# A change to a kernel

A Trainium2 kernel in Tile for eight cores. Each change is traced through the code before it is run; then its result is given, and at the end why.

## The inputs

From the reference program:

~~~python
D_MODEL = 1024
BATCH = 1
SEQ = 1024
DEPTH = 1
CHUNK = 64
D_MIX = D_MODEL
N_MIXERS = 4
GROUP_W = D_MIX // N_MIXERS
POOL_CH = GROUP_W
POOL_WINDOWS = (2, 4, 8, 16)
POOL_GROUPS = len(POOL_WINDOWS)
POOL_GROUP_CH = POOL_CH // POOL_GROUPS
SGU_CH = GROUP_W
SGU_HEADS = 4
SGU_HEAD_CH = SGU_CH // SGU_HEADS
SGU_BLOCK = 128
SCONV_CH = GROUP_W
SCONV_WIDTH = 3
SSD_INNER = GROUP_W
SSD_HEADDIM = 64
SSD_HEADS = SSD_INNER // SSD_HEADDIM
SSD_GROUPS = 2
SSD_STATE = 128
SSD_CONV = 4
SSD_CHUNK = CHUNK
SSD_BC = SSD_GROUPS * SSD_STATE
SSD_CONV_CH = SSD_INNER + 2 * SSD_BC
IN_COLS = POOL_CH + 2 * SGU_CH + 3 * SCONV_CH + 2 * SSD_INNER + 2 * SSD_BC + SSD_HEADS
D_FF = ((8 * D_MODEL + 3 * 256 - 1) // (3 * 256)) * 256
EPS = 1e-6
kernel_name = 'hybrid_parallel_head_group_streaming_encoder'
_first_inputs = setup_float32
_narrow_inputs = setup_float32
~~~

The reference program's inputs, by name, type and shape, before any split over the cores:

~~~text
x: bfloat16 [1, 1024, 1024]
norm_mix_g: bfloat16 [1, 1024]
w_in: bfloat16 [1, 1024, 2564]
pool_w: bfloat16 [1, 4, 64, 64]
pool_b: bfloat16 [1, 256]
pool_scale: bfloat16 [1, 256]
sgu_ln_g: bfloat16 [1, 256]
sgu_ln_b: bfloat16 [1, 256]
sgu_w: bfloat16 [1, 4, 128, 128]
sgu_b: bfloat16 [1, 4, 128]
sconv_w: bfloat16 [1, 3, 256]
ssd_conv_w: bfloat16 [1, 4, 768]
ssd_conv_b: bfloat16 [1, 768]
ssd_dt_bias: bfloat16 [1, 4]
ssd_a_log: bfloat16 [1, 4]
ssd_d: bfloat16 [1, 4]
ssd_norm_g: bfloat16 [1, 256]
w_out: bfloat16 [1, 1024, 1024]
norm_ffn_g: bfloat16 [1, 1024]
w_gate: bfloat16 [1, 1024, 2816]
w_up: bfloat16 [1, 1024, 2816]
w_down: bfloat16 [1, 2816, 1024]
final_norm_g: bfloat16 [1024]
~~~

## The kernel

This version passes the check below.

~~~python
import numpy as np
import ml_dtypes
from concourse import bass, mybir
BF = mybir.dt.bfloat16
F32 = mybir.dt.float32
ACT = mybir.ActivationFunctionType
OP = mybir.AluOpType
AX = mybir.AxisListType
EPS = 1e-6
FF = 352
FT = ((0, 128), (128, 256), (256, 352))
def input_shard_spec():
    mesh = ("core_a", "core_b", "hbm")
    return {
        "w_gate": (None, None, mesh),
        "w_up": (None, None, mesh),
        "w_down": (None, mesh, None),
    }
def _tables():
    band = np.zeros((8, 144, 4, 128), np.float32)
    for p in range(8):
        for g, win in enumerate((2, 4, 8, 16)):
            for l in range(128):
                cnt = min(p * 128 + l + 1, win)
                for j in range(win):
                    t = 16 + l - j
                    if p == 0 and t < 16:
                        continue
                    band[p, t, g, l] += 1.0 / cnt
                band[p, 16 + l, g, l] -= 1.0
    tab = np.zeros((8, 80), np.float32)
    for p in range(8):
        for q in range(8):
            for r in range(8):
                if q < r < p:
                    tab[p, q * 8 + r] = 1.0
            tab[p, 64 + q] = 0.0 if q < p else -1e30
        tab[p, 72] = 1.0 if p > 0 else 0.0
    blk = np.kron(np.eye(16, dtype=np.float32), np.ones((8, 8), np.float32))
    return blk, band.astype(ml_dtypes.bfloat16), tab
def kernel(tc, ins, outs):
    nc = tc.nc
    out = outs[0]
    pe, act, dve, pool, sp = nc.tensor, nc.scalar, nc.vector, nc.gpsimd, nc.sync
    G8 = [list(range(8))]
    blk_np, band_np, tab_np = _tables()
    blk_d = nc.inline_tensor(blk_np, name="blk_tab")
    band_d = nc.inline_tensor(band_np, name="band_tab")
    tab_d = nc.inline_tensor(tab_np, name="core_tab")
    from contextlib import ExitStack
    es = ExitStack()
    with es:
        cst = es.enter_context(tc.sbuf_pool(name="cst", bufs=1))
        wk = es.enter_context(tc.sbuf_pool(name="wk", bufs=1))
        psA = es.enter_context(tc.psum_pool(name="psA", bufs=4))
        psS = es.enter_context(tc.psum_pool(name="psS", bufs=2))
        psH = es.enter_context(tc.psum_pool(name="psH", bufs=2))
        def st(shape, dt, name):
            return wk.tile(shape, dt, name=name)
        def bank(name="bank"):
            return psA.tile([128, 512], F32, name=name, tag="bank")
        def sbank(name="sbank", dt=F32):
            return psS.tile([128, 512 if dt == F32 else 1024], dt, name=name, tag="sbank")
        w_in = ins["w_in"]
        def wcols(name, lo, hi, eng):
            t = cst.tile([128, 8, hi - lo], BF, name=name)
            eng.dma_start(out=t[:], in_=w_in[0, :, lo:hi].rearrange("(k p) c -> p k c", p=128))
            return t
        ag = st([128, 8, 132], F32, "ag")
        ag0 = [st([128, 8, 8, 16], BF, f"ag0_{h}") for h in range(2)]
        agc = [None] + [st([128, 8, 8, 32], BF, f"agc{c}") for c in range(1, 4)]
        rec = [st([128, 8, 128], BF, f"rec{m}") for m in range(8)]
        og = st([128, 8, 1024], BF, "og")
        cc = es.enter_context(tc.collective(
            replica_groups=G8, sems=22,
            shared_outs=[t[:] for t in [ag] + ag0 + agc[1:] + rec + [og]]))
        sems = list(cc.sems)
        es.enter_context(tc.manual_schedule())
        def bcast(dst, src, sem, **kw):
            inc = cc.remote_dma_broadcast_einops(dst, src, remote_sem=sem, **kw)
            cc.wait_inc(sem, inc, acquire=[dst])
        def gate(dma, on):
            tc.add_manual_dep(dma.ins, on.ins.name,
                              mybir.DependencyInfo(mybir.DependencyClass.Sync, mybir.DependencyReason.DATA),
                              reason="gate")
        warm = cst.tile([128, 512], BF, name="warm")
        dve.memset(warm[:], 0.0)
        pid = sp.partition_id()
        wS = cst.tile([128, 8, 772], BF, name="wS", tag="wS")
        w_in_r = w_in[0, :, :].rearrange("(k p) c -> p k c", p=128)
        act.dma_start(out=wS[:, 0:4, 512:772], in_=w_in_r[:, 0:4, 2304:2564])
        prmA = cst.tile([32, 128], BF, name="prmA")
        act.dma_start(out=prmA[0:8, :], in_=ins["norm_mix_g"][0, :].rearrange("(k p) -> k p", p=128))
        act.dma_start(out=prmA[8:32, :], in_=ins["ssd_conv_w"][0, :, :].rearrange("t (j p) -> (t j) p", p=128))
        act.preload_act_table_set("natural_log_exp_and_others")
        x_in = ins["x"]
        xo = st([128, 1024], BF, "xo")
        sp.dma_start(out=xo[:], in_=x_in[0, bass.ds(pid * 128, 128), :])
        xh = st([16, 1024], BF, "xh")
        sp.dma_start(out=xh[:], in_=x_in[0, bass.ds(((pid + 7) % 8) * 128 + 112, 16), :])
        tab = cst.tile([128, 80], F32, name="tab")
        sp.dma_start(out=tab[:], in_=tab_d[bass.ds(pid, 1), :].partition_broadcast(128))
        sp.dma_start(out=wS[:, 4:8, 512:772], in_=w_in_r[:, 4:8, 2304:2564])
        sp.dma_start(out=wS[:, :, 256:512], in_=w_in_r[:, :, 2048:2304])
        sp.dma_start(out=wS[:, :, 0:256], in_=w_in_r[:, :, 1792:2048])
        cbrow = cst.tile([128, 768], BF, name="cbrow")
        dve.memset(cbrow[:], 0.0)
        sp.dma_start(out=cbrow[0:1, :], in_=ins["ssd_conv_b"][0:1, :])
        wZ = wcols("wZ", 1536, 1792, sp)
        wP = wcols("wP", 0, 256, sp)
        bando = cst.tile([128, 4, 128], BF, name="bando")
        sp.dma_start(out=bando[:], in_=band_d[bass.ds(pid, 1), 16:144, :, :].rearrange("a t g l -> (a t) g l"))
        bandh = cst.tile([128, 4, 128], BF, name="bandh")
        dve.memset(bandh[:], 0.0)
        sp.dma_start(out=bandh[0:16, :, :], in_=band_d[bass.ds(pid, 1), 0:16, :, :].rearrange("a t g l -> (a t) g l"))
        wV = wcols("wV", 512, 768, sp)
        lng = cst.tile([128, 256], BF, name="lng")
        sp.dma_start(out=lng[:], in_=ins["sgu_ln_g"][0:1, :].partition_broadcast(128))
        lnb = cst.tile([128, 256], BF, name="lnb")
        sp.dma_start(out=lnb[:], in_=ins["sgu_ln_b"][0:1, :].partition_broadcast(128))
        sgw = cst.tile([128, 4, 128], BF, name="sgw")
        sp.dma_start(out=sgw[:], in_=ins["sgu_w"][0, :, :, :].rearrange("h i j -> i h j"))
        sgb = cst.tile([128, 128], BF, name="sgb")
        dve.memset(sgb[:], 0.0)
        sp.dma_start(out=sgb[0:4, :], in_=ins["sgu_b"][0, :, :])
        wU = wcols("wU", 256, 512, sp)
        wC = cst.tile([128, 8, 768], BF, name="wC", tag="wC")
        sp.dma_start(out=wC[:, :, 256:512], in_=w_in_r[:, :, 1024:1280])
        idf = cst.tile([128, 128], F32, name="idf")
        pool.memset(idf[:], 1.0)
        pool.affine_select(idf[:], idf[:], pattern=[[-1, 128]], compare_op=OP.is_equal, fill=0.0, base=0, channel_multiplier=1)
        idb = cst.tile([128, 128], BF, name="idb")
        pool.tensor_copy(idb[:], idf[:])
        tri = cst.tile([128, 128], F32, name="tri")
        pool.memset(tri[:], 1.0)
        pool.affine_select(tri[:], tri[:], pattern=[[1, 128]], compare_op=OP.is_ge, fill=0.0, base=0, channel_multiplier=-1)
        selh = cst.tile([128, 4, 64], BF, name="selh")
        pool.memset(selh[:], 1.0)
        pool.affine_select(selh[:], selh[:], pattern=[[-1, 4], [0, 64]], compare_op=OP.is_equal, fill=0.0, base=0, channel_multiplier=1)
        b4 = cst.tile([128, 12], BF, name="b4")
        pool.dma_start(out=b4[:, 0:4], in_=ins["ssd_dt_bias"][0:1, :].partition_broadcast(128))
        pool.dma_start(out=b4[:, 4:8], in_=ins["ssd_a_log"][0:1, :].partition_broadcast(128))
        pool.dma_start(out=b4[:, 8:12], in_=ins["ssd_d"][0:1, :].partition_broadcast(128))
        ones = cst.tile([128, 128], BF, name="ones")
        dve.memset(ones[:], 1.0)
        mhalf = cst.tile([128, 2], F32, name="mhalf")
        dve.memset(mhalf[:], -0.5)
        epsc = cst.tile([128, 1], F32, name="epsc")
        dve.memset(epsc[:], EPS)
        pw = cst.tile([128, 2, 128], BF, name="pw")
        dve.memset(pw[:], 0.0)
        xp = st([128, 2, 2, 128], BF, "xp")
        dve.memset(xp[:], 0.0)
        xph = st([128, 2, 2, 128], BF, "xph")
        dve.memset(xph[:], 0.0)
        vnb = st([128, 2, 2, 128], BF, "vnb")
        dve.memset(vnb[:], 0.0)
        def warm_pe(n, name):
            w = psH.tile([128, 512], F32, name=name, tag="ph")
            for _ in range(n):
                pe.matmul(w[:], warm[:, 0:128], warm[:], start=True, stop=True)
        warm_pe(5, "warm0")
        ppsA = sbank("ppsA", BF)
        pe.transpose(ppsA[:, 0:32], prmA[:], idb[0:32, 0:32])
        warm_pe(7, "warm1")
        prmT = cst.tile([128, 32], F32, name="prmT")
        dve.tensor_copy(prmT[:], ppsA[:, 0:32])
        dgw = cst.tile([128, 24, 128], BF, name="dgw")
        taps = [t * 6 + j for j in (2, 3, 0, 1, 4, 5) for t in range(4)]
        def diag_dve(i):
            dve.tensor_scalar(dgw[:, i, :], idb[:], prmT[:, 8 + i:9 + i], None, OP.mult)
        def diag_act(i):
            act.activation(dgw[:, i, :], idb[:], ACT.Copy, scale=prmT[:, 8 + i:9 + i])
        for i in taps[0:6]:
            pool.tensor_scalar(dgw[:, i, :], idb[:], prmT[:, 8 + i:9 + i], None, OP.mult)
        prmB = cst.tile([20, 128], BF, name="prmB")
        for r, nm in ((0, "norm_ffn_g"), (14, "pool_b"), (16, "pool_scale"), (18, "ssd_norm_g")):
            n = 8 if r == 0 else 2
            pool.dma_start(out=prmB[r:r + n, :], in_=ins[nm][0, :].rearrange("(k p) -> k p", p=128))
        pool.dma_start(out=prmB[8:14, :], in_=ins["sconv_w"][0, :, :].rearrange("t (j p) -> (t j) p", p=128))
        for g in range(4):
            o = (g % 2) * 64
            pool.dma_start(out=pw[o:o + 64, g // 2, o:o + 64], in_=ins["pool_w"][0, g, :, :])
        sqj = st([128, 1024], BF, "sqj")
        sqk = st([128, 512], BF, "sqk")
        ss = st([128, 2], F32, "ss")
        ssh = st([16, 2], F32, "ssh")
        act.activation(sqj[:, 0:512], xo[:, 0:512], ACT.Square, scale=1.0 / 32.0, accum_out=ss[:, 0:1])
        dve.scalar_tensor_tensor(sqk[:], xo[:, 512:1024], 1.0 / 1024.0, xo[:, 512:1024], OP.mult, OP.mult, accum_out=ss[:, 1:2])
        dve.tensor_scalar(ss[:, 1:2], ss[:, 1:2], EPS, None, OP.add)
        rs = st([128, 1], F32, "rs")
        act.activation(rs[:], ss[:, 0:1], ACT.Ln, bias=ss[:, 1:2])
        act.activation(rs[:], rs[:], ACT.Exp, scale=-0.5)
        act.activation(sqj[0:16, 512:1024], xh[:, 0:512], ACT.Square, scale=1.0 / 32.0, accum_out=ssh[:, 0:1])
        dg = st([128, 128], BF, "dg")
        dve.scalar_tensor_tensor(sqk[0:16, :], xh[:, 512:1024], 1.0 / 1024.0, xh[:, 512:1024], OP.mult, OP.mult, accum_out=ssh[:, 1:2])
        dve.tensor_scalar(ssh[:, 1:2], ssh[:, 1:2], EPS, None, OP.add)
        dve.tensor_scalar(dg[:], idf[:], rs[:, 0:1], None, OP.mult)
        rsh = st([16, 1], F32, "rsh")
        act.activation(rsh[:], ssh[:, 0:1], ACT.Ln, bias=ssh[:, 1:2])
        act.activation(rsh[:], rsh[:], ACT.Exp, scale=-0.5)
        dgh = st([16, 16], BF, "dgh")
        dve.tensor_scalar(dgh[:], idf[0:16, 0:16], rsh[:, 0:1], tab[0:16, 72:73], OP.mult, OP.mult)
        for i in taps[6:8]:
            diag_dve(i)
        hnT = st([128, 8, 144], BF, "hnT")
        pts = []
        for i in range(2):
            pt = bank("pt")
            pts.append(pt)
            for k in range(4):
                pe.matmul(pt[:, k * 128:(k + 1) * 128], xo[:, (i * 4 + k) * 128:(i * 4 + k + 1) * 128], dg[:], start=True, stop=True)
        pth = bank("pth")
        for k in range(8):
            pe.matmul(pth[:, k * 16:(k + 1) * 16], xh[:, k * 128:(k + 1) * 128], dgh[:], start=True, stop=True)
        for k in range(4):
            act.activation(hnT[:, k, 16:144], pts[0][:, k * 128:(k + 1) * 128], ACT.Copy, scale=prmT[:, k:k + 1])
        dve.tensor_tensor(hnT[:, 4:8, 16:144], pts[1][:].rearrange("p (k c) -> p k c", k=4),
                          prmT[:, 4:8].unsqueeze(2).to_broadcast([128, 4, 128]), OP.mult)
        dve.tensor_tensor(hnT[:, :, 0:16], pth[:, 0:128].rearrange("p (k c) -> p k c", k=8),
                          prmT[:, 0:8].unsqueeze(2).to_broadcast([128, 8, 16]), OP.mult)
        for i in taps[8:11]:
            diag_act(i)
        for i in taps[11:14]:
            diag_dve(i)
        warm_pe(2, "warm1b")
        pdt = sbank("pdt")
        for k in range(8):
            pe.matmul(pdt[:, 0:4], hnT[:, k, 16:144], wS[:, k, 768:772], start=(k == 0), stop=(k == 7))
        xbcT = st([128, 6, 144], BF, "xbcT")
        def proj2(j):
            pt = bank("ptp")
            for t in range(2):
                for k in range(8):
                    pe.matmul(pt[:, t * 144:(t + 1) * 144], wS[:, k, (j + t) * 128:(j + t + 1) * 128], hnT[:, k, :],
                              start=(k == 0), stop=(k == 7))
            return pt
        def evac2(eng_copy, j, pt):
            eng_copy(xbcT[:, j:j + 2, :], pt[:, 0:288].rearrange("p (j c) -> p j c", c=144))
        ptC = proj2(4)
        xdt = st([128, 4], F32, "xdt")
        dve.tensor_tensor(xdt[:], pdt[:, 0:4], b4[:, 0:4], OP.add)
        nab = st([128, 4], F32, "nab")
        dve.scalar_tensor_tensor(nab[:], xdt[:], -1.0, xdt[:], OP.mult, OP.min)
        u4 = st([128, 4], F32, "u4")
        act.activation(u4[:], nab[:], ACT.Exp)
        w4 = st([128, 4], F32, "w4")
        dve.tensor_scalar(w4[:], u4[:], 1.0, None, OP.add)
        ln4 = st([128, 4], F32, "ln4")
        act.activation(ln4[:], w4[:], ACT.Ln)
        aex = st([128, 4], F32, "aex")
        act.activation(aex[:], b4[:, 4:8], ACT.Exp)
        act.preload_act_table_set("exp_and_others")
        m4 = st([128, 4], F32, "m4")
        dve.tensor_scalar(m4[:], w4[:], 1.0, None, OP.is_equal)
        d4 = st([128, 4], F32, "d4")
        dve.scalar_tensor_tensor(d4[:], w4[:], -1.0, m4[:], OP.add, OP.add)
        q4 = st([128, 4], F32, "q4")
        dve.reciprocal(d4[:], d4[:])
        dve.tensor_tensor(q4[:], u4[:], d4[:], OP.mult)
        dve.tensor_tensor(ln4[:], ln4[:], m4[:], OP.add)
        r4 = st([128, 4], F32, "r4")
        dve.tensor_tensor(r4[:], ln4[:], q4[:], OP.mult)
        delta = st([128, 4], F32, "delta")
        dve.scalar_tensor_tensor(delta[:], xdt[:], 0.0, r4[:], OP.max, OP.add)
        dA = st([128, 4], F32, "dA")
        dve.scalar_tensor_tensor(dA[:], delta[:], -1.0, aex[:], OP.mult, OP.mult)
        deltaH = st([128, 4], F32, "deltaH")
        dve.tensor_scalar(deltaH[:], delta[:], 0.5, None, OP.mult)
        dH = st([128, 4], F32, "dH")
        dve.tensor_scalar(dH[:], b4[:, 8:12], 0.5, None, OP.mult)
        evac2(act.copy, 4, ptC)
        for i in taps[14:18]:
            diag_act(i)
        for i in taps[18:24]:
            diag_dve(i)
        ptB = proj2(2)
        evac2(dve.tensor_copy, 2, ptB)
        ptX = proj2(0)
        evac2(act.copy, 0, ptX)
        pac = sbank("pac")
        for h in range(4):
            pe.matmul(pac[:, h * 128:(h + 1) * 128], dA[:, h:h + 1].to_broadcast([128, 128]), tri[:], start=True, stop=True)
        pac3 = pac[:].rearrange("p (h l) -> p h l", h=4)
        acd = st([128, 4, 128], F32, "acd")
        acs = st([128, 4], F32, "acs")
        for h in range(4):
            dve.scalar_tensor_tensor(acd[:, h, :], pac3[:, h, :], 1.0, idf[:], OP.mult, OP.mult, accum_out=acs[:, h:h + 1])
        te = st([128, 4], F32, "te")
        dve.tensor_tensor(te[:], pac3[:, :, 127:128].squeeze(2), acs[:], OP.subtract)
        pay = st([128, 132], F32, "pay")
        dve.tensor_copy(pay[:, 128:132], pac3[:, :, 127:128].squeeze(2))
        xbcS = st([128, 6, 128], BF, "xbcS")
        def conv2(j):
            pc = bank("pc")
            for t in range(2):
                s = slice(t * 128, (t + 1) * 128)
                pe.matmul(pc[:, s], cbrow[:, (j + t) * 128:(j + t + 1) * 128], ones[:], start=True, stop=False)
                for k in range(4):
                    pe.matmul(pc[:, s], dgw[:, k * 6 + j + t, :], xbcT[:, j + t, 13 + k:141 + k], start=False, stop=(k == 3))
            return pc
        th = [st([128, 256], F32, f"th{i}") for i in range(3)]
        def silu2(j, pc):
            act.activation(th[j // 2][:], pc[:, 0:256], ACT.Tanh, scale=0.5)
            dve.scalar_tensor_tensor(xbcS[:, j:j + 2, :].rearrange("p j c -> p (j c)"), th[j // 2][:], 1.0, pc[:, 0:256], OP.add, OP.mult)
        pcB = conv2(2)
        pcX = conv2(0)
        ete = st([128, 4], F32, "ete")
        act.activation(ete[:], te[:], ACT.Exp)
        wst = st([128, 4], F32, "wst")
        silu2(2, pcB)
        dve.scalar_tensor_tensor(wst[:], ete[:], 0.25, delta[:], OP.mult, OP.mult)
        silu2(0, pcX)
        eac = st([128, 4], F32, "eac")
        act.activation(eac[:], acs[:], ACT.Exp)
        pz = bank("pz")
        for k in range(8):
            pe.matmul(pz[:, 0:256], hnT[:, k, 16:144], wZ[:, k, :], start=(k == 0), stop=(k == 7))
        ptr = sbank("ptr", BF)
        for j in (2, 3, 0, 1):
            pe.transpose(ptr[:, j * 128:(j + 1) * 128], xbcS[:, j, :], idb[:])
        brow = st([128, 256], BF, "brow")
        act.copy(brow[:], ptr[:, 256:512])
        xrow3 = ptr[:, 0:256].rearrange("p (h c) -> p h c", h=4)
        xw = st([128, 4, 64], BF, "xw")
        dve.tensor_tensor(xw[:], xrow3, wst[:].unsqueeze(2).to_broadcast([128, 4, 64]), OP.mult)
        xdtr = st([128, 4, 64], BF, "xdtr")
        dve.tensor_tensor(xdtr[:], xrow3, deltaH[:].unsqueeze(2).to_broadcast([128, 4, 64]), OP.mult)
        xd = st([128, 4, 64], BF, "xd")
        dve.tensor_tensor(xd[:], xrow3, dH[:].unsqueeze(2).to_broadcast([128, 4, 64]), OP.mult)
        pcC = conv2(4)
        pst = bank("pst")
        for g in range(2):
            pe.matmul(pst[:, g * 128:(g + 1) * 128], brow[:, g * 128:(g + 1) * 128],
                      xw[:, 2 * g:2 * g + 2, :].rearrange("p h c -> p (h c)"), start=True, stop=True)
        pay_i = act.copy(pay[:, 0:128].bitcast(BF), pst[:, 0:256])
        bcast(ag[:], pay[:], sems[0], repeat="R p f -> S p R f")
        sp.dma_start(out=wC[:, :, 512:768], in_=w_in_r[:, :, 1280:1536])
        gate(sp.dma_start(out=wC[:, :, 0:256], in_=w_in_r[:, :, 768:1024]), pay_i)
        wo = cst.tile([128, 8, 1024], BF, name="wo")
        for e in (0, 2, 4, 6):
            sp.dma_start(out=wo[:, e:e + 2, :], in_=ins["w_out"][0, e * 128:(e + 2) * 128, :].rearrange("(k p) c -> p k c", p=128))
        silu2(4, pcC)
        seg = st([128, 4, 128], F32, "seg")
        for h in range(4):
            act.activation(seg[:, h, :], pac3[:, h, :], ACT.Relu, scale=-1.0, bias=acs[:, h:h + 1])
        act.activation(seg[:], seg[:], ACT.Exp, scale=-1.0)
        zt = th[0]
        act.activation(zt[:], pz[:, 0:256], ACT.Tanh, scale=0.5)
        ppsB = sbank("ppsB", BF)
        pe.transpose(ppsB[:, 0:20], prmB[:], idb[0:20, 0:20])
        prmU = cst.tile([128, 20], F32, name="prmU")
        dve.tensor_copy(prmU[:], ppsB[:, 0:20])
        bsc = cst.tile([128, 2], F32, name="bsc")
        dve.tensor_tensor(bsc[:], prmU[:, 14:16], prmU[:, 16:18], OP.mult)
        pv = bank("pv")
        for k in range(8):
            pe.matmul(pv[:, 0:256], hnT[:, k, 16:144], wV[:, k, :], start=(k == 0), stop=(k == 7))
        psc = sbank("psc")
        for g in range(2):
            pe.matmul(psc[:, g * 128:(g + 1) * 128], xbcS[:, 2 + g, :], xbcS[:, 4 + g, :], start=True, stop=True)
        bst = st([128, 6], F32, "bst")
        dve.bn_stats(bst[:], pv[:, 0:256])
        mv = st([128, 2], F32, "mv")
        dve.bn_aggr(mv[:], bst[:])
        rv = st([128, 1], F32, "rv")
        dve.tensor_scalar(rv[:], mv[:, 1:2], EPS, None, OP.add)
        pool.tensor_tensor(rv[:], rv[:], mhalf[:, 0:1], OP.pow)
        dgs = cst.tile([128, 6, 128], BF, name="dgs")
        for i in range(3):
            pool.tensor_scalar(dgs[:, i, :], idb[:], prmU[:, 8 + i:9 + i], None, OP.mult)
        zs = st([128, 256], F32, "zs")
        dve.scalar_tensor_tensor(zs[:], zt[:], 1.0, pz[:, 0:256], OP.add, OP.mult)
        sm = st([128, 2, 128], F32, "sm")
        for g in range(2):
            dve.scalar_tensor_tensor(sm[:, g, :], psc[:, g * 128:(g + 1) * 128], 0.25, tri[:], OP.mult, OP.mult)
        mt = st([128, 4, 128], BF, "mt")
        for g in range(2):
            dve.tensor_tensor(mt[:, 2 * g:2 * g + 2, :], seg[:, 2 * g:2 * g + 2, :],
                              sm[:, g:g + 1, :].to_broadcast([128, 2, 128]), OP.mult)
        eacq = st([128, 4], F32, "eacq")
        dve.tensor_scalar(eacq[:], eac[:], 0.25, None, OP.mult)
        ez = st([128, 4, 64], F32, "ez")
        pool.tensor_tensor(ez[:], zs[:].rearrange("p (h c) -> p h c", h=4),
                           eacq[:].unsqueeze(2).to_broadcast([128, 4, 64]), OP.mult)
        mixT = st([128, 8, 128], BF, "mixT")
        pp1 = bank("pp1")
        for k in range(8):
            pe.matmul(pp1[:, 0:256], hnT[:, k, 16:144], wP[:, k, :], start=(k == 0), stop=(k == 7))
        for k in range(8):
            pe.matmul(pp1[0:16, 256:512], hnT[:, k, 0:16], wP[:, k, :], start=(k == 0), stop=(k == 7))
        for o in range(2):
            act.copy(xp[:, :, o, o * 64:o * 64 + 64], pp1[:, 0:256].rearrange("p (t o c) -> p t o c", t=2, o=2)[:, :, o, :])
        for o in range(2):
            act.copy(xph[0:16, :, o, o * 64:o * 64 + 64], pp1[0:16, 256:512].rearrange("p (t o c) -> p t o c", t=2, o=2)[:, :, o, :])
        pwt = sbank("pwt", BF)
        for h in range(4):
            pe.transpose(pwt[:, h * 128:(h + 1) * 128], sgw[:, h, :], idb[:])
        wT = st([128, 4, 128], BF, "wT")
        act.copy(wT[:], pwt[:, 0:512].rearrange("p (h i) -> p h i", h=4))
        pool.memset(wT[64:128, :, 0:64], 0.0)
        pyd = sbank("pyd")
        for h in range(4):
            pe.matmul(pyd[:, h * 64:(h + 1) * 64], idb[:], xd[:, h, :], start=True, stop=False)
            pe.matmul(pyd[:, h * 64:(h + 1) * 64], mt[:, h, :], xdtr[:, h, :], start=False, stop=True)
        pu = bank("pu")
        for t in range(2):
            for k in range(8):
                pe.matmul(pu[:, t * 128:(t + 1) * 128], wU[:, k, t * 128:(t + 1) * 128], hnT[:, k, 16:144], start=(k == 0), stop=(k == 7))
        uT = st([128, 256], BF, "uT")
        act.copy(uT[:], pu[:, 0:256])
        ae = ag[:, :, 128:132]
        dq = st([128, 8, 4, 8], F32, "dq")
        tab3 = tab[:, 0:64].rearrange("p (q r) -> p q r", q=8)
        for h in range(4):
            dve.tensor_tensor(dq[:, :, h, :], tab3, ae[:, :, h].unsqueeze(1).to_broadcast([128, 8, 8]), OP.mult)
        wq = st([128, 8, 4], F32, "wq")
        dve.tensor_reduce(wq[:], dq[:], AX.X, OP.add)
        dve.tensor_tensor(wq[:], wq[:], tab[:, 64:72].unsqueeze(2).to_broadcast([128, 8, 4]), OP.add)
        act.activation(wq[:], wq[:], ACT.Exp)
        act.preload_act_table_set("natural_log_exp_and_others")
        vn = th[2]
        dve.tensor_scalar(vn[:], pv[:, 0:256], mv[:, 0:1], rv[:, 0:1], OP.subtract, OP.mult)
        ydz = st([128, 256], F32, "ydz")
        dve.scalar_tensor_tensor(ydz[:], pyd[:, 0:256], 0.5, zs[:], OP.mult, OP.mult)
        ws = st([128, 7, 4, 64], BF, "ws")
        for q in range(7):
            eng = pool if q in (3, 6) else dve
            eng.tensor_tensor(ws[:, q, :, :], ag[:, q, 0:128].bitcast(BF).rearrange("p (h c) -> p h c", h=4),
                              wq[:, q, :].unsqueeze(2).to_broadcast([128, 4, 64]), OP.mult)
        for i in range(3, 6):
            pool.tensor_scalar(dgs[:, i, :], idb[:], prmU[:, 8 + i:9 + i], None, OP.mult)
        dve.tensor_tensor(vn[:], vn[:], lng[:], OP.mult)
        for o in range(2):
            dve.tensor_tensor(vnb[:, :, o, o * 64:o * 64 + 64], vn[:].rearrange("p (t o c) -> p t o c", t=2, o=2)[:, :, o, :],
                              lnb[:].rearrange("p (t o c) -> p t o c", t=2, o=2)[:, :, o, :], OP.add)
        ppl = bank("ppl")
        for t in range(2):
            dst = ppl[:, t * 128:(t + 1) * 128]
            for o in range(2):
                pe.matmul(dst, xp[:, t, o, :], bando[:, 2 * t + o, :], start=(o == 0), stop=False)
                pe.matmul(dst, xph[:, t, o, :], bandh[:, 2 * t + o, :], start=False, stop=(o == 1))
        plT = st([128, 2, 128], BF, "plT")
        act.copy(plT[:], ppl[:, 0:256].rearrange("p (t l) -> p t l", t=2))
        pcc = bank("pcc")
        for t in range(2):
            for k in range(8):
                pe.matmul(pcc[:, t * 144:(t + 1) * 144], wC[:, k, 256 + t * 128:384 + t * 128], hnT[:, k, :], start=(k == 0), stop=(k == 7))
        ccs = st([128, 288], BF, "ccs")
        act.copy(ccs[:], pcc[:, 0:288])
        pch = bank("pch")
        for t in range(2):
            for k in range(8):
                pe.matmul(pch[:, t * 144:(t + 1) * 144], wC[:, k, 512 + t * 128:640 + t * 128], hnT[:, k, :], start=(k == 0), stop=(k == 7))
        pyo = sbank("pyo")
        for g in range(2):
            for n, q in enumerate((0, 1, 2, 4, 3, 5, 6)):
                pe.matmul(pyo[:, g * 128:(g + 1) * 128], xbcS[:, 4 + g, :],
                          ws[:, q, 2 * g:2 * g + 2, :].rearrange("p h c -> p (h c)"), start=(n == 0), stop=(n == 6))
        pya = bank("pya")
        for t in range(2):
            pe.matmul(pya[:, t * 128:(t + 1) * 128], pw[:, t, :], plT[:, t, :], start=True, stop=True)
        for t in range(2):
            act.activation(mixT[:, t, :], pya[:, t * 128:(t + 1) * 128], ACT.Identity, scale=prmU[:, 16 + t:17 + t], bias=bsc[:, t:t + 1])
        pcb = bank("pcb")
        for t in range(2):
            for k in range(8):
                pe.matmul(pcb[:, t * 128:(t + 1) * 128], wC[:, k, t * 128:(t + 1) * 128], hnT[:, k, 16:144], start=(k == 0), stop=(k == 7))
        pm = bank("pm")
        for t in range(2):
            dst = pm[:, t * 128:(t + 1) * 128]
            pe.matmul(dst, selh[:, 2 * t:2 * t + 2, :].rearrange("p h c -> p (h c)"), sgb[:], start=True, stop=False)
            for o in range(2):
                pe.matmul(dst, vnb[:, t, o, :], wT[:, 2 * t + o, :], start=False, stop=(o == 1))
        tcc = st([128, 2, 144], BF, "tcc")
        dve.tensor_tensor(tcc[:].rearrange("p t c -> p (t c)"), pch[:, 0:288], ccs[:], OP.mult)
        yz = st([128, 256], F32, "yz")
        dve.tensor_tensor(yz[:], pyo[:, 0:256], ez[:].rearrange("p h c -> p (h c)"), OP.mult)
        dve.tensor_tensor(yz[:], yz[:], ydz[:], OP.add)
        yj = th[1]
        ssy = st([128, 2], F32, "ssy")
        act.activation(yj[:, 128:256], yz[:, 128:256], ACT.Square, scale=128.0 ** -0.5, accum_out=ssy[:, 1:2])
        dve.scalar_tensor_tensor(yj[:, 0:128], yz[:, 0:128], 1.0 / 128.0, yz[:, 0:128], OP.mult, OP.mult, accum_out=ssy[:, 0:1])
        rsy = st([128, 2], F32, "rsy")
        act.activation(rsy[:], ssy[:], ACT.Ln, bias=epsc[:])
        act.activation(rsy[:], rsy[:], ACT.Exp, scale=-0.5)
        yn = st([128, 256], BF, "yn")
        dve.tensor_scalar(yn[:, 0:128], yz[:, 0:128], rsy[:, 0:1], None, OP.mult)
        act.activation(yn[:, 128:256], yz[:, 128:256], ACT.Copy, scale=rsy[:, 1:2])
        dve.tensor_tensor(mixT[:, 2:4, :].rearrange("p t l -> p (t l)"), pm[:, 0:256], uT[:], OP.mult)
        pcv = bank("pcv")
        for t in range(2):
            for j in range(3):
                pe.matmul(pcv[:, t * 128:(t + 1) * 128], dgs[:, j * 2 + t, :], tcc[:, t, 14 + j:142 + j], start=(j == 0), stop=(j == 2))
        cbs = st([128, 256], BF, "cbs")
        act.copy(cbs[:], pcb[:, 0:256])
        dve.tensor_tensor(mixT[:, 4:6, :].rearrange("p t l -> p (t l)"), pcv[:, 0:256], cbs[:], OP.mult)
        wgu = cst.tile([128, 2, 8, FF], BF, name="wgu", tag="wS")
        sp.dma_start(out=wgu[:, 0, :, :], in_=ins["w_gate"][0, :, :].rearrange("(k p) c -> p k c", p=128))
        sp.dma_start(out=wgu[:, 1, :, :], in_=ins["w_up"][0, :, :].rearrange("(k p) c -> p k c", p=128))
        ph = [psH.tile([128, 512], F32, name=f"ph{i}", tag="ph") for i in range(2)]
        ph += [sbank(f"ph{i}") for i in (2, 3)]
        qs = [slice(i * 256, (i + 1) * 256) for i in range(4)]
        for i in range(4):
            pe.matmul(ph[i][:, 0:256], idb[:], xo[:, qs[i]], start=True, stop=False)
        for e in range(6):
            if e == 2:
                pyt = psA.tile([128, 1024], BF, name="pyt", tag="bank")
                for g in range(2):
                    pe.transpose(pyt[:, g * 128:(g + 1) * 128], yn[:, g * 128:(g + 1) * 128], idb[:])
                dve.tensor_scalar(mixT[:, 6, :], pyt[:, 0:128], prmU[:, 18:19], None, OP.mult)
                act.activation(mixT[:, 7, :], pyt[:, 128:256], ACT.Copy, scale=prmU[:, 19:20])
            for i in range(4):
                pe.matmul(ph[i][:, 0:256], mixT[:, e, :], wo[:, e, qs[i]], start=False, stop=False)
        for i in range(4):
            for e in (6, 7):
                pe.matmul(ph[i][:, 0:256], mixT[:, e, :], wo[:, e, qs[i]], start=False, stop=(e == 7))
        hb = st([128, 1024], BF, "hb")
        ss2 = st([128, 4], F32, "ss2")
        for i in (0, 2, 3):
            act.activation(sqj[:, qs[i]], ph[i][:, 0:256], ACT.Square, scale=1.0 / 32.0, accum_out=ss2[:, i:i + 1])
        for i in (1, 0):
            dve.tensor_copy(hb[:, qs[i]], ph[i][:, 0:256])
        dve.scalar_tensor_tensor(ss2[:, 0:1], ss2[:, 0:1], EPS, ss2[:, 2:3], OP.add, OP.add)
        dve.scalar_tensor_tensor(sqk[:, 0:256], hb[:, qs[1]], 1.0 / 1024.0, hb[:, qs[1]], OP.mult, OP.mult, accum_out=ss2[:, 1:2])
        dve.tensor_tensor(ss2[:, 1:2], ss2[:, 0:1], ss2[:, 1:2], OP.add)
        rs2 = st([128, 1], F32, "rs2")
        act.activation(rs2[:], ss2[:, 3:4], ACT.Ln, bias=ss2[:, 1:2])
        dve.tensor_copy(hb[:, qs[2]], ph[2][:, 0:256])
        act.activation(rs2[:], rs2[:], ACT.Exp, scale=-0.5)
        act.copy(hb[:, qs[3]], ph[3][:, 0:256])
        act.preload_act_table_set("silu_and_others")
        dg2 = st([128, 128], BF, "dg2")
        dve.tensor_scalar(dg2[:], idf[:], rs2[:, 0:1], None, OP.mult)
        def warm_pe2(n, name):
            w = bank(name)
            for _ in range(n):
                pe.matmul(w[:], warm[:, 0:128], warm[:], start=True, stop=True)
        warm_pe2(4, "warm2")
        gT = st([128, 4, 8, 32], BF, "gT")
        pt2 = []
        for i in range(2):
            pt = bank("pt2")
            pt2.append(pt)
            for k in range(4):
                kk = i * 4 + k
                pe.matmul(pt[:, k * 128:(k + 1) * 128], hb[:, kk * 128:(kk + 1) * 128], dg2[:], start=True, stop=True)
        warm_pe2(7, "warm3")
        gT0 = st([128, 2, 8, 16], BF, "gT0")
        def g_scale(dst, i, lo, n):
            return dve.tensor_tensor(dst[:, i * 4:i * 4 + 4, :], pt2[i][:].rearrange("p (k r) -> p k r", k=4)[:, :, lo:lo + n],
                                     prmU[:, i * 4:i * 4 + 4].unsqueeze(2).to_broadcast([128, 4, n]), OP.mult)
        for h in range(2):
            for i in range(2):
                gT_i = g_scale(gT0[:, h, :, :], i, h * 16, 16)
        for i in range(2):
            g_scale(gT[:, 1, :, :], i, 32, 32)
        for kk in range(8):
            src = pt2[kk // 4][:, (kk % 4) * 128 + 64:(kk % 4) * 128 + 128].rearrange("p (c r) -> p c r", c=2)
            act.activation(gT[:, 2:4, kk, :], src, ACT.Copy, scale=prmU[:, kk:kk + 1])
        for h in range(2):
            bcast(ag0[h][:], gT0[:, h, :, :], sems[(1, 21)[h]], repeat="R p k r -> S p R k r")
        for c in range(1, 4):
            bcast(agc[c][:], gT[:, c, :, :], sems[1 + c], repeat="R p k r -> S p R k r")
        h1 = st([128, 1024], F32, "h1")
        for i in range(4):
            dve.tensor_copy(h1[:, qs[i]], ph[i][:, 0:256])
        wd = cst.tile([128, 3, 1024], BF, name="wd", tag="wC")
        for t, (lo, hi) in enumerate(FT):
            d = sp.dma_start(out=wd[0:hi - lo, t, :], in_=ins["w_down"][0, lo:hi, :])
            if t == 0:
                gate(d, gT_i)
        blk = cst.tile([128, 128], F32, name="blk")
        sp.dma_start(out=blk[:], in_=blk_d[:, :])
        gS = cst.tile([128, 128], BF, name="gS")
        sp.dma_start(out=gS[:], in_=ins["final_norm_g"][:].rearrange("(j n) -> j n", j=8).unsqueeze(0).to_broadcast([16, 8, 128]))
        res = st([128, 8, 128], F32, "res")
        for m in range(8):
            sp.dma_start(out=res[:, m, :], in_=h1[16 * m:16 * m + 16, :].rearrange("i (j n) -> i j n", j=8))
        ff = es.enter_context(tc.sbuf_pool(name="ff", bufs=3))
        hT = [st([128, 3, 2, 8, 16], BF, f"hT{c}") for c in range(4)]
        out_r = out[0, :, :].rearrange("(r m i) c -> m i r c", r=8, m=8)
        def gate_up(c, t):
            lo, hi = FT[t]
            n = hi - lo
            pg = bank("pg")
            if c == 0:
                for h in range(2):
                    for w in range(2):
                        for k in range(8):
                            pe.matmul(pg[0:n, w * 256 + h * 128:w * 256 + h * 128 + 128], wgu[:, w, k, lo:hi], ag0[h][:, :, k, :],
                                      start=(k == 0), stop=(k == 7))
                pat = "p (h r i) -> p h r i"
                dst = hT[c][0:n, t, :, :, :]
            else:
                for w in range(2):
                    for k in range(8):
                        pe.matmul(pg[0:n, w * 256:w * 256 + 256], wgu[:, w, k, lo:hi], agc[c][:, :, k, :], start=(k == 0), stop=(k == 7))
                pat = "p (r h i) -> p r h i"
                dst = hT[c][0:n, t, :, :, :].rearrange("p h r i -> p r h i")
            sg = ff.tile([128, 256], F32, name="sg")
            act.activation(sg[0:n, :], pg[0:n, 0:256], ACT.Silu)
            dve.tensor_tensor(dst, sg[0:n, :].rearrange(pat, r=8, h=2),
                              pg[0:n, 256:512].rearrange(pat, r=8, h=2), OP.mult)
        def down(m):
            c, half = m // 2, m % 2
            if half == 0:
                pd = [psH.tile([128, 512], F32, name=f"pd{i}", tag="ph") for i in range(2)]
            else:
                pd = [sbank(f"pd{i}") for i in range(2)]
            part = ff.tile([128, 1024], BF, name="part", bufs=4)
            order = [(i, t) for i in range(2) for t in range(3)]
            if m == 6:
                order = [(0, 0), (0, 1), (1, 0), (1, 1), (0, 2), (1, 2)]
            for i, t in order:
                lo, hi = FT[t]
                n = hi - lo
                pe.matmul(pd[i][:], hT[c][0:n, t, half, :, :].rearrange("p r i -> p (r i)"),
                          wd[0:n, t, i * 512:(i + 1) * 512], start=(t == 0), stop=(t == 2))
            act.copy(part[:, 0:512], pd[0][:])
            if m == 7:
                act.copy(part[:, 512:768], pd[1][:, 0:256])
                dve.tensor_copy(part[:, 768:1024], pd[1][:, 256:512])
            else:
                dve.tensor_copy(part[:, 512:1024], pd[1][:])
            bcast(rec[m][:], part[:], sems[5 + m], rearrange="R (S i) (j n) -> S (i j) R n", sizes={"j": 8})
        h2 = [st([128, 128], F32, f"h2_{m}") for m in range(8)]
        ss3 = [st([128, 2], F32, f"ss3_{p}") for p in range(4)]
        def reduce_dve(m):
            dve.tensor_reduce(h2[m][:], rec[m][:].rearrange("p r n -> p n r"), AX.X, OP.add)
            dve.tensor_tensor(h2[m][:], h2[m][:], res[:, m, :], OP.add)
            square(m)
        def reduce_pe(m):
            pr = bank("pr")
            for r in range(8):
                pe.matmul(pr[:, 0:128], idb[:], rec[m][:, r, :], start=(r == 0), stop=(r == 7))
            dve.tensor_tensor(h2[m][:], pr[:, 0:128], res[:, m, :], OP.add)
            square(m)
        def square(m):
            sq = ff.tile([128, 128], F32, name="sq")
            dve.scalar_tensor_tensor(sq[:], h2[m][:], 1.0 / 1024.0, h2[m][:], OP.mult, OP.mult, accum_out=ss3[m // 2][:, m % 2:m % 2 + 1])
        def send(m, rs3):
            o = ff.tile([128, 128], BF, name="o", bufs=4)
            dve.scalar_tensor_tensor(o[:], h2[m][:], rs3, gS[:], OP.mult, OP.mult)
            dst = og[16 * m:16 * m + 16, :, :]
            bcast(dst, o[:], sems[13 + m], repeat="R (i j) n -> S i R (j n)", sizes={"j": 8})
            sp.dma_start(out=out_r[m], in_=dst)
        def final_pool(p):
            pss = bank("pss")
            pe.matmul(pss[:, 0:2], blk[:], ss3[p][:], start=True, stop=True)
            rs3 = ff.tile([128, 2], F32, name="rs3")
            dve.tensor_scalar(rs3[:], pss[:, 0:2], EPS, None, OP.add)
            pool.tensor_tensor(rs3[:], rs3[:], mhalf[:], OP.pow)
            return rs3
        def final_act(ms):
            lo, n = ms[0] % 2, len(ms)
            pss = bank("pss")
            pe.matmul(pss[:, 0:n], blk[:], ss3[ms[0] // 2][:, lo:lo + n], start=True, stop=True)
            rs3 = ff.tile([128, 2], F32, name="rs3a")
            act.activation(rs3[:, 0:n], pss[:, 0:n], ACT.Ln, bias=epsc[:])
            act.activation(rs3[:, 0:n], rs3[:, 0:n], ACT.Exp, scale=-0.5)
            return rs3
        for t in range(3):
            gate_up(0, t)
        gate_up(1, 0)
        down(0)
        gate_up(1, 1)
        down(1)
        gate_up(1, 2)
        reduce_dve(0)
        gate_up(2, 0)
        down(2)
        reduce_dve(1)
        gate_up(2, 1)
        down(3)
        r0 = final_pool(0)
        send(0, r0[:, 0:1])
        gate_up(2, 2)
        send(1, r0[:, 1:2])
        reduce_dve(2)
        reduce_dve(3)
        gate_up(3, 0)
        down(4)
        gate_up(3, 1)
        r1 = final_pool(1)
        send(2, r1[:, 0:1])
        send(3, r1[:, 1:2])
        down(5)
        reduce_dve(4)
        gate_up(3, 2)
        act.preload_act_table_set("natural_log_exp_and_others")
        down(6)
        r2 = final_act((4,))
        send(4, r2[:, 0:1])
        down(7)
        reduce_pe(5)
        reduce_pe(6)
        r3 = final_act((5,))
        r4 = final_act((6,))
        send(5, r3[:, 0:1])
        reduce_pe(7)
        send(6, r4[:, 0:1])
        r5 = final_act((7,))
        send(7, r5[:, 0:1])
~~~

## The check

Each version is built for the chip and then run in the instruction-level simulator with its race detector on. The run must end, and the outputs must be finite and agree with the reference within bounds. A version can fail by a data race, a semaphore race, a deadlock, NaN or inf, wrong values, a read of memory that it has not written, or a refusal by the build. The simulator fills memory that was never written with NaN and refuses most reads of bytes that still belong to an earlier tile. Tile gives a tile its slot at its first write; tiles of one tag take their slots in the order in which the code first writes them, while other ready work may be reordered; a deadlock over slots is found when the kernel is built.

## Change 1, to the kernel above

~~~diff
--- before.py
+++ after.py
@@ -329,6 +329,9 @@
         xd = st([128, 4, 64], BF, "xd")
         dve.tensor_tensor(xd[:], xrow3, dH[:].unsqueeze(2).to_broadcast([128, 4, 64]), OP.mult)
         pcC = conv2(4)
+        pv = bank("pv")
+        for k in range(8):
+            pe.matmul(pv[:, 0:256], hnT[:, k, 16:144], wV[:, k, :], start=(k == 0), stop=(k == 7))
         pst = bank("pst")
         for g in range(2):
             pe.matmul(pst[:, g * 128:(g + 1) * 128], brow[:, g * 128:(g + 1) * 128],
@@ -353,9 +356,6 @@
         dve.tensor_copy(prmU[:], ppsB[:, 0:20])
         bsc = cst.tile([128, 2], F32, name="bsc")
         dve.tensor_tensor(bsc[:], prmU[:, 14:16], prmU[:, 16:18], OP.mult)
-        pv = bank("pv")
-        for k in range(8):
-            pe.matmul(pv[:, 0:256], hnT[:, k, 16:144], wV[:, k, :], start=(k == 0), stop=(k == 7))
         psc = sbank("psc")
         for g in range(2):
             pe.matmul(psc[:, g * 128:(g + 1) * 128], xbcS[:, 2 + g, :], xbcS[:, 4 + g, :], start=True, stop=True)
@@ -580,49 +580,74 @@
         ff = es.enter_context(tc.sbuf_pool(name="ff", bufs=3))
         hT = [st([128, 3, 2, 8, 16], BF, f"hT{c}") for c in range(4)]
         out_r = out[0, :, :].rearrange("(r m i) c -> m i r c", r=8, m=8)
+        def rows_of(c, k, h=None):
+            if c == 0:
+                return ag0[h][:, :, k, :]
+            if h is None:
+                return agc[c][:, :, k, :]
+            return agc[c][:, :, k, h * 16:h * 16 + 16]
         def gate_up(c, t):
             lo, hi = FT[t]
-            n = hi - lo
             pg = bank("pg")
             if c == 0:
                 for h in range(2):
                     for w in range(2):
                         for k in range(8):
-                            pe.matmul(pg[0:n, w * 256 + h * 128:w * 256 + h * 128 + 128], wgu[:, w, k, lo:hi], ag0[h][:, :, k, :],
+                            pe.matmul(pg[:, w * 256 + h * 128:w * 256 + h * 128 + 128], wgu[:, w, k, lo:hi], rows_of(0, k, h),
                                       start=(k == 0), stop=(k == 7))
                 pat = "p (h r i) -> p h r i"
-                dst = hT[c][0:n, t, :, :, :]
+                dst = hT[c][:, t, :, :, :]
             else:
                 for w in range(2):
                     for k in range(8):
-                        pe.matmul(pg[0:n, w * 256:w * 256 + 256], wgu[:, w, k, lo:hi], agc[c][:, :, k, :], start=(k == 0), stop=(k == 7))
+                        pe.matmul(pg[:, w * 256:w * 256 + 256], wgu[:, w, k, lo:hi], rows_of(c, k), start=(k == 0), stop=(k == 7))
                 pat = "p (r h i) -> p r h i"
-                dst = hT[c][0:n, t, :, :, :].rearrange("p h r i -> p r h i")
+                dst = hT[c][:, t, :, :, :].rearrange("p h r i -> p r h i")
             sg = ff.tile([128, 256], F32, name="sg")
-            act.activation(sg[0:n, :], pg[0:n, 0:256], ACT.Silu)
-            dve.tensor_tensor(dst, sg[0:n, :].rearrange(pat, r=8, h=2),
-                              pg[0:n, 256:512].rearrange(pat, r=8, h=2), OP.mult)
+            act.activation(sg[:], pg[:, 0:256], ACT.Silu)
+            dve.tensor_tensor(dst, sg[:].rearrange(pat, r=8, h=2), pg[:, 256:512].rearrange(pat, r=8, h=2), OP.mult)
+        def row_tile(c):
+            pr = bank("prow")
+            pr4 = pr[:, 0:384].rearrange("p (h w n) -> p h w n", h=2, w=2)
+            for h in range(2):
+                for k in range(8):
+                    pe.matmul(pr4[:, h, :, :], rows_of(c, k, h), wgu[:, :, k, 256:352], start=(k == 0), stop=(k == 7))
+            sg = ff.tile([128, 2, 96], F32, name="sgr", bufs=2)
+            act.activation(sg[:], pr4[:, :, 0, :], ACT.Silu)
+            hr = ff.tile([128, 2, 96], BF, name="hr", bufs=2)
+            dve.tensor_tensor(hr[:], sg[:], pr4[:, :, 1, :], OP.mult)
+            return hr
+        def row_turn(c, hr):
+            pt = psA.tile([128, 1024], BF, name="prt", tag="bank")
+            for h in range(2):
+                pe.transpose(pt[0:96, h * 128:(h + 1) * 128], hr[:, h, :], idb[:])
+            act.copy(hT[c][0:96, 2, :, :, :].rearrange("p h r i -> p (h r i)"), pt[0:96, 0:256])
         def down(m):
             c, half = m // 2, m % 2
             if half == 0:
                 pd = [psH.tile([128, 512], F32, name=f"pd{i}", tag="ph") for i in range(2)]
             else:
                 pd = [sbank(f"pd{i}") for i in range(2)]
+            pieces = [(pd[0], 0, 512), (pd[1], 512, 1024)]
+            if m == 7:
+                pieces = [(pd[0], 0, 512), (pd[1], 512, 768), (bank("pd2"), 768, 1024)]
             part = ff.tile([128, 1024], BF, name="part", bufs=4)
-            order = [(i, t) for i in range(2) for t in range(3)]
-            if m == 6:
+            if m == 7:
+                order = [(i, t) for i in range(3) for t in range(3)]
+            elif m == 6:
+                order = [(0, 0), (0, 2), (1, 0), (1, 2), (0, 1), (1, 1)]
+            else:
                 order = [(0, 0), (0, 1), (1, 0), (1, 1), (0, 2), (1, 2)]
+            seen = {}
             for i, t in order:
                 lo, hi = FT[t]
                 n = hi - lo
-                pe.matmul(pd[i][:], hT[c][0:n, t, half, :, :].rearrange("p r i -> p (r i)"),
-                          wd[0:n, t, i * 512:(i + 1) * 512], start=(t == 0), stop=(t == 2))
-            act.copy(part[:, 0:512], pd[0][:])
-            if m == 7:
-                act.copy(part[:, 512:768], pd[1][:, 0:256])
-                dve.tensor_copy(part[:, 768:1024], pd[1][:, 256:512])
-            else:
-                dve.tensor_copy(part[:, 512:1024], pd[1][:])
+                ps, c0, c1 = pieces[i]
+                seen[i] = seen.get(i, 0) + 1
+                pe.matmul(ps[:, 0:c1 - c0], hT[c][0:n, t, half, :, :].rearrange("p r i -> p (r i)"),
+                          wd[0:n, t, c0:c1], start=(seen[i] == 1), stop=(seen[i] == 3))
+            for i, (ps, c0, c1) in enumerate(pieces):
+                (dve.tensor_copy if i == len(pieces) - 1 else act.copy)(part[:, c0:c1], ps[:, 0:c1 - c0])
             bcast(rec[m][:], part[:], sems[5 + m], rearrange="R (S i) (j n) -> S (i j) R n", sizes={"j": 8})
         h2 = [st([128, 128], F32, f"h2_{m}") for m in range(8)]
         ss3 = [st([128, 2], F32, f"ss3_{p}") for p in range(4)]
@@ -632,19 +657,23 @@
             square(m)
         def reduce_pe(m):
             pr = bank("pr")
+            pe.matmul(pr[:, 0:128], idf[:], res[:, m, :], start=True, stop=False)
             for r in range(8):
-                pe.matmul(pr[:, 0:128], idb[:], rec[m][:, r, :], start=(r == 0), stop=(r == 7))
-            dve.tensor_tensor(h2[m][:], pr[:, 0:128], res[:, m, :], OP.add)
-            square(m)
+                pe.matmul(pr[:, 0:128], idb[:], rec[m][:, r, :], start=False, stop=(r == 7))
+            act.activation(sqj[:, 0:128], pr[:, 0:128], ACT.Square, scale=1.0 / 32.0, accum_out=ss3[m // 2][:, m % 2:m % 2 + 1])
+            h2[m] = pr[:, 0:128]
         def square(m):
             sq = ff.tile([128, 128], F32, name="sq")
             dve.scalar_tensor_tensor(sq[:], h2[m][:], 1.0 / 1024.0, h2[m][:], OP.mult, OP.mult, accum_out=ss3[m // 2][:, m % 2:m % 2 + 1])
-        def send(m, rs3):
+        def send(m, rs3, store_now=True):
             o = ff.tile([128, 128], BF, name="o", bufs=4)
-            dve.scalar_tensor_tensor(o[:], h2[m][:], rs3, gS[:], OP.mult, OP.mult)
-            dst = og[16 * m:16 * m + 16, :, :]
-            bcast(dst, o[:], sems[13 + m], repeat="R (i j) n -> S i R (j n)", sizes={"j": 8})
-            sp.dma_start(out=out_r[m], in_=dst)
+            o_i = dve.scalar_tensor_tensor(o[:], h2[m][:], rs3, gS[:], OP.mult, OP.mult)
+            bcast(og[16 * m:16 * m + 16, :, :], o[:], sems[13 + m], repeat="R (i j) n -> S i R (j n)", sizes={"j": 8})
+            if store_now:
+                store(m)
+            return o_i
+        def store(m):
+            return sp.dma_start(out=out_r[m], in_=og[16 * m:16 * m + 16, :, :])
         def final_pool(p):
             pss = bank("pss")
             pe.matmul(pss[:, 0:2], blk[:], ss3[p][:], start=True, stop=True)
@@ -654,40 +683,45 @@
             return rs3
         def final_act(ms):
             lo, n = ms[0] % 2, len(ms)
-            pss = bank("pss")
+            pss = bank("pss") if ms[0] == 4 else psH.tile([128, 512], F32, name="pssh", tag="ph")
             pe.matmul(pss[:, 0:n], blk[:], ss3[ms[0] // 2][:, lo:lo + n], start=True, stop=True)
             rs3 = ff.tile([128, 2], F32, name="rs3a")
             act.activation(rs3[:, 0:n], pss[:, 0:n], ACT.Ln, bias=epsc[:])
             act.activation(rs3[:, 0:n], rs3[:, 0:n], ACT.Exp, scale=-0.5)
             return rs3
-        for t in range(3):
-            gate_up(0, t)
+        gate_up(0, 0)
+        gate_up(0, 1)
+        hr = row_tile(0)
         gate_up(1, 0)
+        row_turn(0, hr)
         down(0)
         gate_up(1, 1)
         down(1)
-        gate_up(1, 2)
+        hr = row_tile(1)
         reduce_dve(0)
         gate_up(2, 0)
+        row_turn(1, hr)
         down(2)
         reduce_dve(1)
         gate_up(2, 1)
         down(3)
         r0 = final_pool(0)
         send(0, r0[:, 0:1])
-        gate_up(2, 2)
+        hr = row_tile(2)
         send(1, r0[:, 1:2])
         reduce_dve(2)
+        gate_up(3, 0)
+        row_turn(2, hr)
+        down(4)
         reduce_dve(3)
-        gate_up(3, 0)
-        down(4)
-        gate_up(3, 1)
+        hr = row_tile(3)
+        down(5)
         r1 = final_pool(1)
         send(2, r1[:, 0:1])
         send(3, r1[:, 1:2])
-        down(5)
+        row_turn(3, hr)
         reduce_dve(4)
-        gate_up(3, 2)
+        gate_up(3, 1)
         act.preload_act_table_set("natural_log_exp_and_others")
         down(6)
         r2 = final_act((4,))
@@ -697,8 +731,11 @@
         reduce_pe(6)
         r3 = final_act((5,))
         r4 = final_act((6,))
-        send(5, r3[:, 0:1])
+        send(5, r3[:, 0:1], False)
+        send(6, r4[:, 0:1], False)
         reduce_pe(7)
-        send(6, r4[:, 0:1])
         r5 = final_act((7,))
-        send(7, r5[:, 0:1])
+        o_i = send(7, r5[:, 0:1], False)
+        gate(store(5), o_i)
+        store(6)
+        store(7)
~~~

### Trace

1. The hunks.
 - pv: its eight matmuls move from after ppsB to between pcC and pst (psA tag "bank", 4 slots).
 - gate_up: loses `n` and now uses all 128 partitions, for t = 0, 1 only. `rows_of` is new.
 - row_tile and row_turn: new bank tiles "prow" and "prt", and ff tags "sgr" and "hr" with 2 slots each. They produce the t = 2 slice of hT.
 - down: pieces, with a third bank for m = 7, new t orders, and start/stop taken from a counter.
 - reduce_pe: the residual enters through PE, the square moves to ACT, and h2[m] becomes a PSUM view.
 - send: split from the store. final_act: tag "ph" for m = 5, 6, 7.
 - The driver order changes, and store(5) is gated on the last `o`.

2. pv. It reads hnT and wV. `wV = wcols("wV", 512, 768, sp)` is issued long before. The bank order becomes pcB, pcX, pz, pcC, pv, pst, pp1, pu, ppl. The fifth tile, pv, needs pcB or pcX, which the two silu2 calls free; PE already waits for those at the ptr transposes. pst takes the other one. In strict rotation pp1 would wait for pz (last read by zs), pu for pcC (silu2(4)), and ppl for pv. Does wq or vn need ppl or anything later on PE? wq needs ag, whose payload comes from pst, before ppl; rv comes from bn_stats and pool. There is no cycle, at most a delay.

3. gate_up. FT[0] and FT[1] are 128 wide, so `pg[:, ...]` is fully written: for c = 0 by w*256 + h*128, for the others by two 256-column halves. The call with t = 2 has vanished, so the question is who writes hT[c][:, 2].

4. row_tile(0). Stationary `ag0[h][:, :, k, :]` is [128, 8, 16], so 128 columns ordered (r i). Moving `wgu[:, :, k, 256:352]` is [128, 2, 96], 192 columns. The output `pr4[:, h, :, :]` is columns h*192 to h*192+192, so 384 fp32 = 1536 bytes, inside one bank. For c = 1, `agc[c][:, :, k, h*16:h*16+16]` has the same shape. Group h = 1 starts after h = 0 has finished, so clearing the bits harms nothing. The stationary operand has two free dims; that is ordinary stepping along the partition, with dim 0 one row per step, as the Trainium skill asks of engine operands. The printed lines do not show how the builder takes a 3-D stationary operand. Silu reads w = 0, and the DVE product has only one PSUM input (w = 1).

5. row_turn. hr[:, h, :] is [128, 96], the identity is 128 by 128, and the output is `pt[0:96, h*128:...]` in BF, dense with even runs. Column h*128 + r*16 + i matches hT's (h r i) order, and down reads hT[c][0:96, 2, half]. Order of calls: down(0) follows row_turn(0). down(2) follows gate_up(1,0), gate_up(1,1) and row_turn(1). down(4) follows row_turn(2). down(6) follows row_turn(3) and gate_up(3,1). Every slice has its writer. hr has two slots and each is consumed before the tile after next.

6. down. For m = 6 the order is (0,0),(0,2),(1,0),(1,2),(0,1),(1,1). `seen` gives t = 0 the start and t = 1 the stop, with pd[0] and pd[1] in different banks. For m = 7 the pieces are 512, 256 and 256 wide, with nine matmuls and three groups in three banks. The copies cover 0:512, 512:768 and 768:1024. For m below 6 the pieces are 512 and 512 with last stop at t = 2. All of part is written before bcast.

7. reduce_pe(5). The first matmul is fp32 by fp32 (idf, res) with start; eight bf16 matmuls then accumulate without start into the same 128 columns. PSUM accumulates in fp32 and the flags are per instruction, so a mixed-dtype group holds. Scaling by 1/32 before squaring equals the old 1/1024. sqj is written by ACT alone. Could ACT's Square and send's DVE read collide on that bank? send needs rs3, rs3 needs pss, and pss needs ss3, which Square writes. The data chain separates them. `h2[m][:]` slices an AP, legal in form; gS is in SBUF, so one PSUM tensor input.

8. Tail slots. Bank order: pss of r1, prt(3), pg(3,1), pss of r2, pd2, pr5, pr6, pr7. In rotation pd2 waits for r1's add, pr5 for the prt copy, pr6 for the Silu and product, pr7 for r2's Ln; none of these follows its waiter. On "ph", pssh5 and pssh6 take down(6)'s two slots after their copies, and pssh7 waits for r3's Ln, which needs only Square 5. rs3a's fourth tile needs send(4)'s read done, which comes earlier on the DVE.

9. Stores. og rows for m = 5, 6, 7 are read after each bcast's `cc.wait_inc(sem, inc, acquire=[dst])`, on separate semaphores 18, 19, 20. `gate(store(5), o_i)` waits for send 7's DVE op, which needs rec[7] from part 7 of every core; those broadcasts precede any of these stores.

10. Cross-core waits. reduce_dve(4) sits on the DVE before the gate_up(3,1) product. It needs down(4) from all cores, and down(4) stands before it everywhere. reduce_dve(3) precedes down(5) and needs only down(3). Silu calls end before the preload, and Square is already used under the natural-log set earlier.

11. Space, in bytes per partition with 32-byte padding. cst: 48512 + 27776 + 224 small = 76512. wk: 53376 + 7168 + 14544 + 21248 + 23296 + 1168 = 120800. Old ff: 3072 + 8192 + 1536 + 1024 + 192 = 14016. The old sum is 211328. sgr adds 1536 and hr 768, giving 213632 against about 208 KiB: over by 640 or more if every tile() counts. But h2_5, h2_6 and h2_7 are now never written: `h2[m] = pr[:, 0:128]` replaces them before any write. A tile gets its slot at its first write, so their 1536 bytes drop out. That leaves 212096, with at most 896 to spare. Whether the pool reserves space by tag at the call is not printed.

12. Weighing. No race, cycle or unwritten read was found. The riskiest new access is the PSUM-resident h2 read by send, closed by the Square, ss3, pss, rs3 chain. The remaining danger is a build refusal over the narrow space margin or the 3-D stationary operand. The forecast is a pass.

Verdict before the run: it passes the check (chance of passing: 73 in 100).

### Result

The version was refused by the build.

~~~text
AssertionError: matmul: the stationary operand (lhsT) lowers to [[1024, 128], [128, 8], [1, 16]], which must be a [K, M] pattern with exactly one free dimension (got 3 dims including the partition dim); slice or rearrange lhsT so its free dims merge (the compiler back end: "RHS AP can only have one free dimension")
~~~

## Trying a fix

The build refuses a stationary operand lowered to [[1024, 128], [128, 8], [1, 16]]. Those numbers are `ag0[h][:, :, k, :]`: a row of 8*8*16 = 1024 elements over 128 partitions, eight senders 128 elements apart, and 16 rows each. The eight runs of 16 are not adjacent, so two free dimensions remain where one is allowed. The change's `row_tile` brings this about by making `rows_of(c, k, h)` stationary; `gate_up` only uses such views as moving operands. The `agc[c]` form, with senders 256 apart and 16 of 32 rows taken, has the same fault. A repair must supply 128 adjacent elements in (r i) order for each k. Packing locally into `dgw`, unused since the convolutions, serves both sources, leaves the broadcasts alone and takes no new space.

~~~diff
--- before.py
+++ after.py
@@ -611,6 +611,7 @@
             pr4 = pr[:, 0:384].rearrange("p (h w n) -> p h w n", h=2, w=2)
             for h in range(2):
+                dve.tensor_copy(dgw[:, h * 8:h * 8 + 8, :].rearrange("p k (r i) -> p r k i", r=8), rows_of(c, slice(None), h))
                 for k in range(8):
-                    pe.matmul(pr4[:, h, :, :], rows_of(c, k, h), wgu[:, :, k, 256:352], start=(k == 0), stop=(k == 7))
+                    pe.matmul(pr4[:, h, :, :], dgw[:, h * 8 + k, :], wgu[:, :, k, 256:352], start=(k == 0), stop=(k == 7))
             sg = ff.tile([128, 2, 96], F32, name="sgr", bufs=2)
             act.activation(sg[:], pr4[:, :, 0, :], ACT.Silu)
~~~

Each stationary operand becomes `dgw[:, h * 8 + k, :]`, one dense run of 128 in the same (r i) order, so `row_turn` still fits. Tile orders each copy after the broadcast arrives and after the earlier readers of `dgw`; the DVE work ahead of it needs only earlier sends, so no cycle appears. No space is added. Remaining risks are the narrow space total, the unwritten h2 tiles, and the fp32 matmul opening a bf16 group, all hidden until now. Chance of passing: 70 in 100.

The patched version was refused by the build.

~~~text
ValueError: Not enough space for pool "ff" with 15.9375 kb per partition, max_allocated=0 in MemoryType.SB. There was 15.15625 kb per partition left
Pool allocated at kernel.py:580
~~~

### A second try, on top of the first

The stationary-operand fault is gone; a fault of space that it hid now shows. The pool "ff" asks for 15.9375 kb, 16320 bytes: sg 3072, part 8192, sq 1536, o 1024, the two rs3 tags 192, and, added by the change, sgr 2 * 768 and hr 2 * 384. Only 15.15625 kb, 15520 bytes, are left, so 800 are missing; without the additions the pool takes 14016. The line `sg = ff.tile([128, 2, 96], F32, name="sgr", bufs=2)` alone adds 1536. A repair must free at least 800. `th[0]`, last read by `zs`, is float32 and 256 wide, so it can hold those 192 columns. The h2 tiles for m = 5 to 7, which `reduce_pe` replaces unwritten, likely still take 1536 bytes in wk; they go too.

~~~diff
--- before.py
+++ after.py
@@ -614,8 +614,8 @@
                 for k in range(8):
                     pe.matmul(pr4[:, h, :, :], dgw[:, h * 8 + k, :], wgu[:, :, k, 256:352], start=(k == 0), stop=(k == 7))
-            sg = ff.tile([128, 2, 96], F32, name="sgr", bufs=2)
-            act.activation(sg[:], pr4[:, :, 0, :], ACT.Silu)
+            sg = th[0][:, 0:192].rearrange("p (h n) -> p h n", h=2)
+            act.activation(sg, pr4[:, :, 0, :], ACT.Silu)
             hr = ff.tile([128, 2, 96], BF, name="hr", bufs=2)
-            dve.tensor_tensor(hr[:], sg[:], pr4[:, :, 1, :], OP.mult)
+            dve.tensor_tensor(hr[:], sg, pr4[:, :, 1, :], OP.mult)
             return hr
         def row_turn(c, hr):
@@ -651,5 +651,5 @@
                 (dve.tensor_copy if i == len(pieces) - 1 else act.copy)(part[:, c0:c1], ps[:, 0:c1 - c0])
             bcast(rec[m][:], part[:], sems[5 + m], rearrange="R (S i) (j n) -> S (i j) R n", sizes={"j": 8})
-        h2 = [st([128, 128], F32, f"h2_{m}") for m in range(8)]
+        h2 = [st([128, 128], F32, f"h2_{m}") for m in range(5)] + [None] * 3
         ss3 = [st([128, 2], F32, f"ss3_{p}") for p in range(4)]
         def reduce_dve(m):
~~~

The pool falls to 14784 bytes against at least 15520 left, so it fits whether or not the dropped h2 tiles counted. Each Silu into `th[0]` waits for the previous product, which stands earlier on the DVE and needs nothing later, so no cycle arises. `h2[m]` for 5 to 7 is assigned before `send` reads it. What remains is unproven by a run: the fp32 start of a bf16 group, the tail's bank slots and the cross-core order. Chance of passing: 77 in 100.

The patched version passed the check.

The patch cures both faults. The passing run confirms that packed rows are accepted as lhsT and that the pool now fits; it was not run on a chip. It gives up the two Silu buffers: one `th[0]` and one packed area in `dgw` make successive `row_tile` calls wait for earlier readers. The `th[0]` edit and the dropped h2 tiles were run only together, so neither is proven alone. The `agc` views are packed as well. The first try's "must supply 128 adjacent elements" is stricter than the message, which asks only for one free dim; `dA[:, h:h + 1].to_broadcast([128, 128])`, a stationary operand of step 0, builds.

## Why change 1 failed

The rule, that lhsT may have exactly one free dim, comes from the build's message. Two free dims such as these, with counts of 8 and 16, merge only if the outer step equals the inner count times the inner step. Before the change such views stood only on the moving side, in `gate_up`, where they were accepted.

The second rule concerns space: a pool must fit, with all its tags and slots, in what the other pools leave. The old row pieces went through `gate_up` and its existing sg slots; the change added tags of their own beside them. The first patch left every pool size as it was, so the failing version would have met this refusal too once past the operand.

On a chip. The build refuses this version, so no program exists and nothing reaches a chip.

The trace in hindsight. Step 4 saw the shape and passed it: "The stationary operand has two free dims; that is ordinary stepping along the partition". The dim-0 rule it cited fixes where partitions come from, not how many free dims lhsT may have. Step 12 listed the operand as a danger yet forecast a pass, so the cause was only partly reached. The kernel before the change hints at the limit: its multi-dim stationary slices are flattened, as in `selh[:, 2 * t:2 * t + 2, :].rearrange("p h c -> p (h c)")`.

Step 11 named the other danger but settled it wrongly. Its face-value sum, 640 bytes over, was near the refusal; its relief, that the three unwritten h2 tiles "drop out", was not borne out. By its own sums ff would have 15680 bytes with those tiles counted and 17216 without. The build reported 15520, which fits the first to within 160 bytes that the sums do not explain. The patched version no longer creates those tiles.

To carry over. When a change swaps matmul operands so that a multi-dim view becomes lhsT, write out its steps and counts and check that the free dims merge into one; acceptance of the same view as moving operand does not establish that. When it also adds tiles, count every tag with all its slots in the space sum, including the tags of tiles never written.
